# A change to a kernel

A Trainium2 kernel in Tile. Each change is traced through the code before it is run; then its result is given, and at the end why.

## The inputs

From the reference program:

~~~python
D_MODEL = 1024
BATCH = 1
SEQ = 2048
DEPTH = 1
HEAD_DIM = 64
N_HEADS_A = 8
N_KV_A = 2
N_HEADS_B = 8
N_KV_B = 2
WIDTH_A = N_HEADS_A * HEAD_DIM
WIDTH_B = N_HEADS_B * HEAD_DIM
MIX_WIDTH = WIDTH_A + WIDTH_B
Q_BLOCK = 128
WINDOW = 128
GRID_W = 64
ROPE_THETA = 10000.0
EPS = 1e-6
D_FF = ((8 * D_MODEL + 3 * 256 - 1) // (3 * 256)) * 256
IN_COLS = (N_HEADS_A + 2 * N_KV_A + N_HEADS_B + 2 * N_KV_B) * HEAD_DIM
SPLITS = tuple(int(s) for s in np.cumsum([WIDTH_A, N_KV_A * HEAD_DIM, N_KV_A * HEAD_DIM,
                                           WIDTH_B, N_KV_B * HEAD_DIM])[:])
kernel_name = "hybrid_axial_global_windowed_sink_gqa_encoder"
_drawn_inputs = setup_inputs
def setup_inputs(seed: int = 0) -> dict:
    key = jax.random.key(seed)
    ks = jax.random.split(key, 16)
    f32 = jnp.float32
    def gain(k, n):
        return 1.0 + 0.05 * jax.random.normal(k, (DEPTH, n), f32)
    def dense(k, fan_in, fan_out):
        return jax.random.normal(k, (DEPTH, fan_in, fan_out), f32) * fan_in ** -0.5
    return {
        "x": jax.random.normal(ks[0], (BATCH, SEQ, D_MODEL), f32),
        "norm_mix_pre": gain(ks[1], D_MODEL),
        "w_in": dense(ks[2], D_MODEL, IN_COLS),
        "q_norm_a": gain(ks[3], HEAD_DIM),
        "k_norm_a": gain(ks[4], HEAD_DIM),
        "sink_b": 0.5 * jax.random.normal(ks[5], (DEPTH, N_HEADS_B), f32),
        "group_norm_a": gain(ks[6], WIDTH_A),
        "group_norm_b": gain(ks[7], WIDTH_B),
        "w_out": dense(ks[8], MIX_WIDTH, D_MODEL),
        "norm_mix_post": gain(ks[9], D_MODEL),
        "norm_ffn_pre": gain(ks[10], D_MODEL),
        "w_gate": dense(ks[11], D_MODEL, D_FF),
        "w_up": dense(ks[12], D_MODEL, D_FF),
        "w_down": dense(ks[13], D_FF, D_MODEL),
        "norm_ffn_post": gain(ks[14], D_MODEL),
    }
def setup_inputs(seed=0):
    import zlib
    import numpy as np
    out = dict(_drawn_inputs(seed))
    spreads = {}
    factors = {'sink_b': 8.0}
    for name, (base, spread) in spreads.items():
        noise = np.random.default_rng([zlib.crc32(name.encode()), seed]).standard_normal(out[name].shape)
        drawn = base * np.exp(spread * noise) if base else spread * noise
        out[name] = __import__('jax').numpy.asarray(drawn.astype(out[name].dtype))
    for name, factor in factors.items():
        out[name] = (out[name] * factor).astype(out[name].dtype)
    return out
~~~

## The kernel

This version passes the check below. Parts that the changes do not touch are left out, as marked.

~~~python
from contextlib import ExitStack
import numpy as np
import concourse.bass as bass
import concourse.tile as tile
from concourse import mybir
from concourse.masks import make_identity
from concourse._compat import with_exitstack
F32 = mybir.dt.float32
F32R = mybir.dt.float32r
AF = mybir.ActivationFunctionType
ALU = mybir.AluOpType
AX = mybir.AxisListType
PSUM = bass.MemoryType.PSUM
DRAM = bass.MemoryType.DRAM
P = 128
S = 2048
D = 1024
NT = S // P
NK = D // P
HD = 64
DFF = 2816
NFF = DFF // P
CH = 512
NCH = S // CH
TPC = CH // P
EPS = 1e-6
SAFE_SCORE = 40.0
AHEAD = 3
LATE = 2
HP = 0
GAP = 400
LAG = AHEAD + LATE + 7
POOL_KT = tuple(k for k in range(NT) if k not in (7, 14, 15))
DVE_HI = ()
PREP_NS = 500
P1W = 18000
MX_NS = 200
TAILW = 18000
KV_NS = 3500
ES_ROW = 96
B0 = 432
BLAG = 2
PB = 2
GU_ORDER = (1, 6, 2, 7, 5, 4, 3)
FX_P = (1, 6)
W_BUFS = 5
WD_BUFS = 18
TAIL = 3
XR = 3
def f32(ap):
    return ap.bitcast(F32)
def r32(ap):
    return ap.bitcast(F32R)
ROWS = (slice(0, HD), slice(HD, P))
def mix(*streams):
    live = [[0.0, total, gen] for total, gen in streams]
    while live:
        s = min(live, key=lambda e: e[0] / e[1])
        try:
            s[0] += next(s[2])
        except StopIteration:
            live.remove(s)
def chain(*gens):
    for g in gens:
        yield from g
class Layer:
    def __init__(self, ctx, tc, ins, out):
# ... lines 68 to 71 left out
        dram = ctx.enter_context(tc.tile_pool(name="dram", bufs=1, space=DRAM))
        def scratch(name, shape, n):
            return [dram.tile(shape, F32, name=f"{name}{i}") for i in range(n)]
# ... lines 75 to 85 left out
        cp = ctx.enter_context(tc.tile_pool(name="const", bufs=1))
        self.sm = ctx.enter_context(tc.tile_pool(name="small", bufs=3))
        self.ident = cp.tile([P, P], F32, name="ident")
        make_identity(nc, self.ident)
        self.z1 = cp.tile([P, P], F32R, name="z1")
        nc.vector.memset(f32(self.z1)[:, 0:HD], 0.0)
        nc.vector.memset(f32(self.z1)[:, HD:P], 1.0)
        self.ones2 = cp.tile([P, 2], F32, name="ones2")
        nc.vector.memset(self.ones2, 1.0)
        self.mhalf = cp.tile([P, 16], F32, name="mhalf")
        nc.vector.memset(self.mhalf, -0.5)
        self.sink_b = cp.tile([P, 8], F32, name="sink_b")
        self.sink_c = cp.tile([8, 1], F32, name="sink_c")
        self.flag = cp.tile([1, 1], mybir.dt.int32, name="flag")
        self.gg = cp.tile([P, 8], F32, name="gg")
        self.gpre = cp.tile([P, NK], F32, name="gpre")
        self.gf = cp.tile([P, NK], F32, name="gf")
    def pool(self, name, bufs=1, side="left", psum=False):
        kw = {"space": PSUM} if psum else {}
        c = ExitStack()
        p = c.enter_context(self.tc.tile_pool(name=name, bufs=bufs, side=side, reuse_waits="tile", **kw))
        return p, c.close
    def load(self, dst, src, eng=None):
        (eng or self.nc.sync).dma_start(out=dst, in_=src)
    def bcast_row(self, dst, src):
        self.load(dst, src.partition_broadcast(P))
    def rsqrt(self, out, ssq, n, w):
        nc = self.nc
        ms = self.sm.tile([P, 16], F32, tag="ms", name="ms")
        nc.vector.tensor_scalar(ms[:, :w], ssq, 1.0 / n, EPS, op0=ALU.mult, op1=ALU.add)
        nc.gpsimd.tensor_tensor(out, ms[:, :w], self.mhalf[:, :w], op=ALU.pow)
    def bank(self, pool, tag, bufs=1):
        return pool.tile([P, 512], F32, tag=tag, bufs=bufs, name=tag)
    def mm_bank(self):
        return self.bank(self.ps, "mm", 3)
    def run(self):
        nc, tc = self.nc, self.tc
        self.ps, close_ps = self.pool("ps", psum=True)
        self.bp, close_b = self.pool("bp", 2)
        ps_p, close_pp = self.pool("ps_p", psum=True, side="right")
        self.ps_p = ps_p
        self.wp, close_wp = self.pool("wp", 2)
        self.wq, close_wq = self.pool("wq", 1, side="right")
        self.load(self.gpre, self.i["norm_mix_pre"].rearrange("(k p) -> p k", p=P))
        self.xts, self.pre, self.nat = {}, {}, {}
# ... lines 131 to 136 left out
        for g in (self.prep(0), self.prep(1)):
            for _ in g:
                pass
        mix((2 * 15552, self.proj((0, 1))), (24000, self.wait(20000, self.prep(2))))
        for t in range(2, NT):
            b = []
            last = t == NT - 1
            if t == 2:
                b += [self.heads(0), self.late_rope(1), self.heads(1)]
            else:
                if t >= 3 and not last:
                    b += [self.battn(t - 3), self.bfin(t - 3)]
                b += [self.heads(t - 1)]
            b += [self.prep(t + 1)] if t + 1 < NT else []
            if not last:
                b += [self.bmax(t - 2)]
            mix((15552, self.proj((t,))), (P1W, chain(*b)))
        close_wq()
        close_pp()
        close_kv = self.open_kv()
        self.load_kv(0)
        b = [self.battn(NT - 4), self.bfin(NT - 4), self.bmax(NT - 3), self.battn(NT - 3), self.bfin(NT - 3),
             self.heads(NT - 1)]
        for _ in chain(*b):
            pass
        close_wp()
        close_a = self.open_a(False)
        tail = chain(self.bmax(NT - 2), self.battn(NT - 2), self.bfin(NT - 2),
                     self.bmax(NT - 1), self.battn(NT - 1), self.bfin(NT - 1))
        mix((TAILW, tail), (36000, self.take(32 + LAG)), (36000, self.rest_kv()))
        close_b()
        self.rest(close_a, close_kv, close_ps)
        reg = nc.values_load(self.flag[0:1, 0:1], min_val=0, max_val=1)
        with tc.If(reg > 0):
            self.general()
    def general(self):
        self.ps, close_ps = self.pool("ps", psum=True)
        close_kv = self.open_kv()
        for q in range(NT // 4):
            self.load_kv(q)
        close_a = self.open_a(True)
        self.shifts()
        for _ in self.take(32 + LAG):
            pass
        self.rest(close_a, close_kv, close_ps)
    def open_a(self, general):
        self.shifted = general
        self.ap, close_a = self.pool("ap", 2, side="right")
        self.ps_a, self.close_pa = self.pool("ps_a", psum=True, side="right")
        self.stream = self.attn()
        self.unit = 0
        return close_a
    def rest(self, close_a, close_kv, close_ps):
        self.op, close_op = self.pool("op", 2)
        self.load_w_out()
        self.ffn_consts(self.op)
        early = {6 + (i * 8) // 8: i for i in range(8)}
        for t in range(1, NT):
            side = [self.outproj(t - 1)]
            if t in early:
                side.append(self.ffn_prep(early[t], lambda: self.op.tile([P, D], F32, tag="xr", bufs=XR, name="xr"),
                                          lambda: self.bank(self.ps_a, "ow")))
            mix((33000, self.take(32 * t + 32 + LAG)), (11300 + 9 * GAP + 8 * PREP_NS * (len(side) - 1), chain(*side)))
        for _ in self.take(1 << 30):
            pass
        close_a()
        close_kv()
        close_ps()
        self.wg = self.i["w_gate"].rearrange("(k p) n -> p k n", p=P)
        self.wu = self.i["w_up"].rearrange("(k p) n -> p k n", p=P)
        self.fx, close_fx = self.pool("fx", side="right")
        self.ps_g, close_g = self.pool("ps_g", psum=True)
        self.ngu = 0
        for _ in self.outproj(NT - 1):
            pass
        close_op()
        self.close_pa()
        self.fl, close_fl = self.pool("fl")
        self.ps_h, close_h = self.pool("ps_h", psum=True, side="right")
        self.ffn_consts(self.fl)
        NJ = NFF // 2
        for c in range(2):
            X = {}
            def sweep(c=c, X=X):
                for j in range(NJ):
                    yield from self.gate_up(c, j, X, j == 0)
            if c == 0:
                prep = chain(*(self.ffn_prep(t, self.st, self.gu_bank) for t in range(8, NT)))
                mix((NJ * 56 * 648, sweep()), (8 * 9 * PREP_NS, self.wait(3000, prep)))
            else:
                for _ in sweep():
                    pass
        close_fl()
        close_fx()
        self.fd, close_fd = self.pool("fd", side="right")
        self.gfp = self.fd.tile([P, D], F32, tag="gfp", bufs=1, name="gfp")
        self.bcast_row(self.gfp, self.i["norm_ffn_post"])
        self.down()
        close_fd()
        close_h()
        close_g()
    def wait(self, ns, gen):
        yield ns
        yield from gen
    def small_consts(self):
        nc = self.nc
        gains = self.sm.tile([1, 2, HD], F32, tag="gains", bufs=1, name="gains")
        big = self.sm.tile([1, 4], F32, tag="big", bufs=1, name="big")
# ... lines 245 to 258 left out
    def b_consts(self):
        nc, bp = self.nc, self.bp
        self.G = self.wp.tile([P, 2, 2, HD], F32, tag="G", bufs=1, name="G")
# ... lines 262 to 266 left out
        self.band = bp.tile([P, 3 * P], F32, tag="band", bufs=1, name="band")
# ... lines 268 to 272 left out
        self.VB = [bp.tile([P, 2, 2, P], F32R, tag=f"VB{r}", bufs=1, name=f"VB{r}") for r in range(self.NR)]
        self.K2B = [bp.tile([HD + 1, 2, P], F32R, tag=f"K2B{r}", bufs=1, name=f"K2B{r}") for r in range(self.NR)]
# ... lines 275 to 278 left out
        self.va = [self.wp.tile([P, 2, 192], F32R, tag=f"va{r}", bufs=1, name=f"va{r}") for r in range(1)]
        self.K2A = [self.wp.tile([HD + 1, 2, P], F32R, tag=f"K2A{r}", bufs=1, name=f"K2A{r}") for r in range(1)]
# ... lines 281 to 284 left out
    def load_w_in(self, k0, k1):
        nc, wp = self.nc, self.wp
        w_in = self.i["w_in"].rearrange("(k p) n -> p k n", p=P)
        if k0 == 0:
            self.w_hi = self.wq.tile([P, NK, 1536], F32R, tag="w_hi", bufs=1, name="w_hi")
            self.w_lo = self.wq.tile([P, NK, 1536], F32R, tag="w_lo", bufs=1, name="w_lo")
        for k in range(k0, k1):
            for n in range(3):
                raw = self.bp.tile([P, 512], F32, tag=("pf", "ph", "pl")[n], bufs=(2, PB, PB)[n], name="wraw")
                if n < 2:
# ... lines 295 to 297 left out
                    srcs = [raw[:, g * 256:(g + 1) * 256].rearrange("p (q d) -> p q d", d=HD) for g in range(2)]
                else:
                    self.load(raw.rearrange("p (a c) -> p a c", a=2),
                              w_in[:, k].rearrange("p (a c) -> p a c", a=2)[:, :, 512:768])
# ... lines 302 to 307 left out
    def load_x(self, t):
        if t < NT and t not in self.xts:
            if t == 1:
                x_t = self.wp.tile([P, 2, 640], F32, tag="nat", bufs=1, name="x_t")
                x_t = x_t.rearrange("p a b -> p (a b)")[:, 0:D]
            else:
                x_t = self.wp.tile([P, D], F32, tag="x", bufs=1, name="x_t")
            self.load(x_t, self.i["x"][t * P:(t + 1) * P, :])
            self.xts[t] = x_t
    def prep(self, t):
# ... lines 318 to 320 left out
        tab = wp.tile([P, 4, HD], F32, tag="tab", name="tab")
        self.load(tab, self.i["rope"][t * P:(t + 1) * P])
        hl = []
        for h in range(2):
            tp = self.bank(self.ps, "oo", 2) if t == 2 else self.mm_bank()
            for k in range(4):
                nc.tensor.transpose(out=tp[:, k * P:(k + 1) * P],
                                    in_=x_t[:, (h * 4 + k) * P:(h * 4 + k + 1) * P], identity=self.ident)
            xh = wp.tile([P, 4, P], F32R, tag="xh", bufs=4, name="xh")
            xl = wp.tile([P, 4, P], F32R, tag="xl", bufs=4, name="xl")
# ... lines 331 to 335 left out
        ssq = sm.tile([P, 1], F32, tag="ssq", name="ssq")
        nc.scalar.activation(x_t, x_t, AF.Square, accum_out=ssq)
        rstd = sm.tile([P, 2], F32, tag="rstd", name="rstd")
        self.rsqrt(rstd[:, 0:1], ssq, D, 1)
        nc.vector.tensor_scalar(rstd[:, 1:2], rstd[:, 0:1], 0.125, None, op0=ALU.mult)
        TA = wp.tile([P, 2, 2, HD], F32, tag="TA", bufs=2, name="TA")
# ... lines 342 to 344 left out
    def proj(self, tiles):
        nc = self.nc
        pq = {}
        for j, t in enumerate(tiles):
            pq[t] = [self.bank(self.ps_p, "pp", 3) if j == 0 else self.mm_bank() for _ in range(3)]
        for k in range(NK):
            for j, (wn, first, last) in enumerate(((0, True, False), (1, False, False), (0, False, True))):
                w = (self.w_hi, self.w_lo)[wn]
                for t in tiles:
                    lhs = self.pre[t][0][k // 4][j // 2][:, k % 4, :]
                    for n in range(3):
                        nc.tensor.matmul(pq[t][n], lhsT=lhs, rhs=w[:, k, n * 512:(n + 1) * 512],
                                         start=(k == 0 and first), stop=(k == NK - 1 and last))
                    yield 648
        for j, t in enumerate(tiles):
            self.evac(t, pq[t])
            if j == 0:
                self.rope(t)
    def evac(self, t, pq):
        nc = self.nc
        rstd = self.pre[t][1]
        nat = self.wp.tile([P, 2, 640], F32, tag="nat", bufs=1, name="nat")
        kv = pq[2].rearrange("p (a b) -> p a b", a=2)
# ... lines 368 to 378 left out
    def late_rope(self, t):
        self.rope(t)
        return
        yield
    def rope(self, t):
# ... lines 384 to 388 left out
        sq = wp.tile([P, 640], F32, tag="rs", bufs=1, name="sq")
        nc.scalar.activation(sq, a, AF.Square)
        ss = sm.tile([P, 10], F32, tag="ss", name="ss")
        nc.vector.tensor_reduce(ss, sq.rearrange("p (h d) -> p h d", d=HD), axis=AX.X, op=ALU.add)
        f = sm.tile([P, 10], F32, tag="f", name="f")
        self.rsqrt(f, ss, HD, 10)
        res = []
        for grp in (1, 0):
# ... lines 397 to 399 left out
            rc = wp.tile([P, 640], F32, tag=f"rc{grp}", bufs=1, name="rc")
            rs = wp.tile([P, 640], F32, tag="rs", bufs=1, name="rs")
            rc3 = rc.rearrange("p (h d) -> p h d", d=HD)
            rs3 = rs.rearrange("p (h d) -> p h d", d=HD)
            if grp == 0:
                parts = ((slice(0, 8), TA[:, 0, 0, :], TA[:, 0, 1, :]), (slice(8, 10), TA[:, 1, 0, :], TA[:, 1, 1, :]))
            else:
                parts = ((slice(0, 10), tab[:, 2, :], tab[:, 3, :]),)
            for hs, C, Sn in parts:
# ... lines 409 to 412 left out
                nc.vector.tensor_tensor(rs3[:, hs, 32:64], src[:, hs, 0:32],
                                        Sn[:, 32:64].unsqueeze(1).broadcast_to([P, n, 32]), op=ALU.mult)
            nc.vector.tensor_tensor(rc, rc, rs, op=ALU.add)
            res.append(rc3)
        self.roped = res[::-1]
    def heads(self, t):
        nc, wp, bp = self.nc, self.wp, self.bp
        ra, rb = self.roped
        RA = wp.tile([P, 2, 512], F32R, tag="RA", bufs=1, name="RA")
        RB = bp.tile([P, 2, 512], F32R, tag="RB", bufs=3, name="RB")
        tk = self.mm_bank()[:, 0:2 * P].rearrange("p (a c) -> p a c", a=2)
        for j, src in ((1, rb), (0, ra)):
            nc.tensor.transpose(out=tk[:, j, :], in_=src[:, 8:10, :].rearrange("p h d -> p (h d)"),
                                identity=self.ident)
        K1A = wp.tile([P, 2, P], F32R, tag="K1A", bufs=1, name="K1A")
        K2A = self.K2A[0]
        k2b = self.K2B[t % self.NR]
        dst = []
        for s in ((t - 4) // 4, t // 4, (t + 4) // 4):
            pos = t - (4 * s - 1)
            if 0 <= s < NT // 4 and 0 <= pos < 6:
                if s not in self.K1B:
                    self.K1B[s] = bp.tile([P, 2, 6 * P], F32R, tag="K1B", bufs=2, name="K1B")
                dst.append(self.K1B[s][:, :, pos * P:(pos + 1) * P])
        for g in range(2):
            for h in range(2):
                for d in dst:
                    nc.scalar.activation(d[ROWS[h], g, :], tk[ROWS[g], 1, :], AF.Copy)
                nc.scalar.activation(K1A[ROWS[h], g, :], tk[ROWS[g], 0, :], AF.Copy)
            nc.vector.tensor_tensor(k2b[0:HD, g, :], tk[ROWS[g], 1, :], f32(dst[0])[ROWS[g], g, :], op=ALU.subtract)
            nc.vector.tensor_tensor(K2A[0:HD, g, :], tk[ROWS[g], 0, :], f32(K1A)[ROWS[g], g, :], op=ALU.subtract)
        self.load(self.K1D[t // 4][t % 4], f32(K1A))
        self.load(self.K2D[t // 4][t % 4], f32(K2A))
        yield 218
        for src, R in ((rb, RB), (ra, RA)):
            tp = self.mm_bank()
            for p in range(4):
                nc.tensor.transpose(out=tp[:, p * P:(p + 1) * P],
                                    in_=src[:, 2 * p:2 * p + 2, :].rearrange("p h d -> p (h d)"), identity=self.ident)
            for g in range(2):
                nc.scalar.activation(R[ROWS[g], g, :], tp[ROWS[g]], AF.Copy)
                nc.vector.tensor_tensor(R[ROWS[1 - g], g, :], tp[ROWS[g]], f32(R)[ROWS[g], g, :], op=ALU.subtract)
            yield 436
        self.load(self.QA[t], f32(RA))
        self.RB[t] = RB
    def kwin(self, t, kb):
        pos = kb - (4 * (t // 4) - 1)
        return self.K1B[t // 4][:, :, pos * P:(pos + 1) * P]
    def bmax(self, t):
        nc, bp, sm = self.nc, self.bp, self.sm
        RB = self.RB[t]
        R2 = bp.tile([ES_ROW + 2, 2, 512], F32R, tag="R2B", bufs=1, name="R2B")
        for g in range(2):
            self.load(f32(R2)[0:HD, g, :], f32(RB)[ROWS[g], g, :])
        self.R2B[t] = R2
        lo = 1 if t == 0 else 0
        hi = 2 if t == NT - 1 else 3
        n = (hi - lo) * P
        s0 = (t % 4 + lo) * P
        seg = self.K1B[t // 4]
        mx = sm.tile([P, 8], F32, tag="mx", name="mx")
        for h in range(8):
            g, p = h // 4, h % 4
            sc = self.mm_bank()
            nc.tensor.matmul(sc[:, 0:n], lhsT=RB[:, g, p * P:(p + 1) * P], rhs=seg[:, g, s0:s0 + n],
                             start=True, stop=True)
            nc.vector.tensor_tensor_reduce(out=sc[:, 0:n], in0=sc[:, 0:n], in1=self.band[:, lo * P:hi * P],
                                           op0=ALU.add, op1=ALU.max, scale=1.0, scalar=-3.0e38,
                                           accum_out=mx[:, h:h + 1])
            yield 163
        nc.vector.tensor_tensor(mx, mx, self.sink_b, op=ALU.max)
        yield MX_NS
        tp = self.mm_bank()
        nc.tensor.transpose(out=tp[0:8, 0:P], in_=mx, identity=self.ident)
        mr = bp.tile([8, P], F32R, tag="mr", bufs=1, name="mr")
        nc.scalar.activation(mr, tp[0:8, 0:P], AF.Copy, scale=-1.0)
        es = bp.tile([8, P], F32, tag="es", bufs=1, name="es")
        nc.scalar.activation(es, f32(mr), AF.Exp, bias=self.sink_c)
        eh = bp.tile([8, 2, P], F32R, tag="eh", bufs=1, name="eh")
        nc.scalar.activation(eh[:, 0, :], es, AF.Copy)
        nc.vector.tensor_tensor(eh[:, 1, :], es, f32(eh)[:, 0, :], op=ALU.subtract)
        self.load(f32(R2)[HD:HD + 1].rearrange("o g (p c) -> o (g p) c", p=4), f32(mr))
        for j in range(2):
            self.load(f32(R2)[ES_ROW + j:ES_ROW + j + 1].rearrange("o g (p c) -> o (g p) c", p=4), f32(eh)[:, j, :])
        yield 109
    def battn(self, t):
        nc, bp = self.nc, self.bp
        RB, R2 = self.RB.pop(t), self.R2B.pop(t)
        kbs = [kb for kb in (t - 1, t, t + 1) if 0 <= kb < NT]
        units = [(g, kb) for g in range(2) for kb in kbs]
        oT = bp.tile([P, 512], F32, tag="oT", bufs=1, name="oT")
        den = bp.tile([P, 512], F32, tag="den", bufs=1, name="den")
        pend, O = {}, {}
        for u in range(len(units) + BLAG):
            if u < len(units):
                g, kb = units[u]
                sc = self.mm_bank()
                nc.tensor.matmul(sc, lhsT=self.kwin(t, kb)[:, g, :], rhs=RB[:, g, :], start=True, stop=False)
                nc.tensor.matmul(sc, lhsT=self.K2B[kb % self.NR][:, g, :], rhs=R2[0:HD + 1, g, :], start=False, stop=True)
                pf = bp.tile([P, 512], F32, tag="pf", bufs=2, name="pf")
                nc.scalar.activation(pf, sc, AF.Exp)
                if kb != t:
                    sg = 1 if kb > t else -1
                    pv = pf.rearrange("p (h c) -> p h c", h=4)
                    nc.gpsimd.affine_select(out=pv, in_=pv, pattern=[[0, 4], [sg, P]], compare_op=ALU.is_ge,
                                            fill=0.0, base=0, channel_multiplier=-sg)
                ph = bp.tile([P, 512], F32R, tag="ph", bufs=PB, name="ph")
                pl = bp.tile([P, 512], F32R, tag="pl", bufs=PB, name="pl")
                nc.scalar.activation(ph, pf, AF.Copy)
                nc.vector.tensor_tensor(pl, pf, f32(ph), op=ALU.subtract)
                pend[u] = ph, pl
                yield 432 if u >= BLAG else B0
            if u >= BLAG:
                g, kb = units[u - BLAG]
                ph, pl = pend.pop(u - BLAG)
                f, l = kb == kbs[0], kb == kbs[-1]
                if f:
                    O[g] = self.bank(self.ps, "oo", 2)
                V = self.VB[kb % self.NR]
                nc.tensor.matmul(O[g], lhsT=V[:, g, 0, :], rhs=ph, start=f, stop=False)
                nc.tensor.matmul(O[g], lhsT=V[:, g, 1, :], rhs=ph, start=False, stop=False)
                nc.tensor.matmul(O[g], lhsT=V[:, g, 0, :], rhs=pl, start=False, stop=False)
                if l:
                    nc.tensor.matmul(O[g], lhsT=self.z1[ES_ROW:ES_ROW + 2, :], rhs=R2[ES_ROW:ES_ROW + 2, g, :],
                                     start=False, stop=True)
                    nc.scalar.activation(den[ROWS[g]], O[g][HD:P], AF.Copy)
                    nc.scalar.activation(oT[ROWS[g]], O[g][0:HD], AF.Copy)
                yield 648
        self.bend = oT, den
    def bfin(self, t):
        oT, den = self.bend
        for j in range(4):
            self.normalize(oT, den, j)
            yield 200
        self.load(self.OB[t], oT)
    def open_kv(self):
        self.kv, close_kv = self.pool("kv", 2, side="right")
        ap = self.kv
        self.K1 = ap.tile([P, NT, 2, P], F32R, tag="K1", bufs=1, name="K1")
        self.K2 = ap.tile([HD + 1, NT, 2, P], F32R, tag="K2", bufs=1, name="K2")
        self.V = ap.tile([P, NT, 2, 192], F32R, tag="V", bufs=1, name="V")
        self.qt, self.fin = {}, {}
        self.nxy, self.ns = 0, 0
        self.load_q(0)
        return close_kv
    def load_kv(self, q):
        ts = slice(4 * q, 4 * q + 4)
        self.load(f32(self.K1)[:, ts], self.K1D[q].rearrange("t p g c -> p t g c"))
        self.load(f32(self.K2)[:, ts], self.K2D[q].rearrange("t p g c -> p t g c"))
        self.load(f32(self.V)[:, ts], self.VD[q].rearrange("t p g c -> p t g c"))
    def rest_kv(self):
        for q in range(1, NT // 4):
            self.load_kv(q)
            yield KV_NS
    def shifts(self):
        nc, ap, sm = self.nc, self.ap, self.sm
        for t in range(NT):
            RA = [ap.tile([P, 512], F32R, tag="pha", bufs=6, name="RAs") for g in range(2)]
            for g in range(2):
                self.load(f32(RA[g]), self.QA[t][:, g, :])
            mx = sm.tile([P, 8, 4], F32, tag="mx4", name="mx4")
            for h in range(8):
                g, p = h // 4, h % 4
                for q in range(4):
                    sc = self.mm_bank()
                    nc.tensor.matmul(sc.rearrange("p (t c) -> p t c", t=4), lhsT=RA[g][:, p * P:(p + 1) * P],
                                     rhs=self.K1[:, 4 * q:4 * q + 4, g, :], start=True, stop=True)
                    nc.vector.tensor_reduce(mx[:, h, q:q + 1], sc, axis=AX.X, op=ALU.max)
            m1 = sm.tile([P, 8], F32, tag="mx", name="m1")
            nc.vector.tensor_reduce(m1, mx, axis=AX.X, op=ALU.max)
            tp = self.mm_bank()
            nc.tensor.transpose(out=tp[0:8, 0:P], in_=m1, identity=self.ident)
            mr = sm.tile([8, P], F32R, tag="mrs", bufs=1, name="mrs")
            nc.scalar.activation(mr, tp[0:8, 0:P], AF.Copy, scale=-1.0)
            self.load(self.SH[t], f32(mr))
        self.load_shift(0)
    def load_q(self, t):
        if t >= NT or t in self.qt:
            return
        R1 = self.kv.tile([P, 2, 512], F32R, tag="R1", name="R1")
        R2 = self.kv.tile([HD + 1, 2, 512], F32R, tag="R2", name="R2")
        self.load(f32(R1), self.QA[t])
        for g in range(2):
            self.load(f32(R2)[0:HD, g, :], self.QA[t][ROWS[g], g, :])
        self.qt[t] = R1, R2
        if t > 0 and self.shifted:
            self.load_shift(t)
    def load_shift(self, t):
        self.load(f32(self.qt[t][1])[HD:HD + 1].rearrange("o g (p c) -> o (g p) c", p=4),
                  self.SH[t].rearrange("(o h) c -> o h c", o=1))
    def s_bank(self, t):
        if t == 0:
            return self.mm_bank()
        self.ns += 1
        return self.bank(self.ps_a, "a1") if self.ns % 4 == 0 else self.mm_bank()
    def xy_banks(self, t):
        if t == 0:
            return [self.bank(self.ps_a, "a1"), self.bank(self.ps_a, "a2")]
        r = []
        for _ in range(2):
            r.append(self.bank(self.ps_a, "a2") if self.nxy % 3 == 2 else self.bank(self.ps, "oo", 2))
            self.nxy += 1
        return r
    def take(self, stop):
        while self.unit < stop:
            try:
                with self.tc.high_priority(offset=HP):
                    c = next(self.stream)
            except StopIteration:
                return
            yield c
    def normalize(self, o, den, j):
        cs = slice(j * P, (j + 1) * P)
        self.nc.vector.reciprocal(den[:, cs], den[:, cs])
        self.nc.vector.tensor_tensor(o[:, cs], o[:, cs], den[:, cs], op=ALU.mult)
    def attn(self):
        nc, ap = self.nc, self.ap
        units = [(t, g, kt) for t in range(NT) for g in range(2) for kt in range(NT)]
        pend, acc, XY, out, later, norm = {}, {}, {}, {}, {}, {}
        for u in range(len(units) + AHEAD + LATE + 6):
            self.unit = u
            if u < len(units):
                t, g, kt = units[u]
                if g == 0 and kt == 8:
                    self.qt.pop(t - 1, None)
                    self.load_q(t + 1)
                R1, R2 = self.qt[t]
                sc = self.s_bank(t)
                nc.tensor.matmul(sc, lhsT=self.K1[:, kt, g, :], rhs=R1[:, g, :], start=True, stop=False)
                n = HD + 1 if self.shifted else HD
                nc.tensor.matmul(sc, lhsT=self.K2[0:n, kt, g, :], rhs=R2[0:n, g, :], start=False, stop=True)
                nc.scalar.activation(sc, sc, AF.Exp)
                ph = ap.tile([P, 512], F32R, tag="pha", bufs=6, name="pha")
                pl = ap.tile([P, 512], F32R, tag="pla", bufs=4, name="pla")
                if kt in DVE_HI:
                    nc.vector.tensor_copy(ph, sc)
                else:
                    nc.scalar.activation(ph, sc, AF.Copy)
                nc.vector.tensor_tensor(pl, sc, f32(ph), op=ALU.subtract)
                if kt in POOL_KT:
                    a = acc.get((t, g))
                    if a is None:
                        acc[t, g] = ph
                    elif a.dtype == F32R:
                        acc[t, g] = ap.tile([P, 512], F32, tag="acc", name="acc")
                        nc.gpsimd.tensor_tensor(acc[t, g], f32(a), f32(ph), op=ALU.add)
                    else:
                        nc.gpsimd.tensor_tensor(a, a, f32(ph), op=ALU.add)
                pend[u] = ph, pl
                yield 432
            if 0 <= u - AHEAD < len(units):
                t, g, kt = units[u - AHEAD]
                ph, pl = pend.pop(u - AHEAD)
                f, l = kt == 0, kt == NT - 1
                if f:
                    XY[t, g] = self.xy_banks(t)
                X, Y = XY[t, g]
                nc.tensor.matmul(X, lhsT=self.V[:, kt, g, 0:P], rhs=ph, start=f, stop=l)
                nc.tensor.matmul(Y, lhsT=self.V[:, kt, g, HD:192], rhs=pl, start=f, stop=False)
                if kt not in POOL_KT:
                    nc.tensor.matmul(Y, lhsT=self.z1, rhs=ph, start=False, stop=False)
                if l:
                    if g == 0:
                        out[t] = (ap.tile([P, 512], F32, tag="oa", bufs=2, name="oa"),
                                  ap.tile([P, 512], F32, tag="dena", bufs=1, name="dena"))
                    oa = out[t][0]
                    nc.scalar.activation(oa[ROWS[g]], X[HD:P], AF.Copy)
                    nc.vector.tensor_tensor(oa[ROWS[g]], X[0:HD], oa[ROWS[g]], op=ALU.add)
                    later[u + LATE] = t, g
                yield 432
            if u in later:
                t, g = later.pop(u)
                oa, den = out[t]
                X, Y = XY.pop((t, g))
                a = acc.pop((t, g))
                ah = ap.tile([P, 512], F32R, tag="aha", bufs=1, name="aha")
                al = ap.tile([P, 512], F32R, tag="ala", bufs=1, name="ala")
                nc.scalar.activation(ah, a, AF.Copy)
                nc.vector.tensor_tensor(al, a, f32(ah), op=ALU.subtract)
                nc.tensor.matmul(Y, lhsT=self.z1, rhs=ah, start=False, stop=False)
                nc.tensor.matmul(Y, lhsT=self.z1, rhs=al, start=False, stop=True)
                nc.scalar.activation(den[ROWS[g]], Y[HD:P], AF.Copy)
                nc.vector.tensor_tensor(oa[ROWS[g]], Y[0:HD], oa[ROWS[g]], op=ALU.add)
                if g == 1:
                    norm[u + 1] = t, oa, den, 0
                yield 432
            if u in norm:
                t, oa, den, j = norm.pop(u)
                self.normalize(oa, den, j)
                if j < 3:
                    norm[u + 1] = t, oa, den, j + 1
                else:
                    self.fin[t] = oa
    def load_w_out(self):
        nc, op = self.nc, self.op
        self.wo_hi = op.tile([P, 8, D], F32R, tag="wo_hi", bufs=1, name="wo_hi")
        self.wo_lo = op.tile([P, 8, D], F32R, tag="wo_lo", bufs=1, name="wo_lo")
        for j in range(8):
            raw = op.tile([P, D], F32, tag="xr", bufs=XR, name="woraw")
            for h in range(2):
                r0 = 512 * (j // 4) + 256 * h + HD * (j % 4)
                self.load(raw[ROWS[h]], self.i["w_out"][r0:r0 + HD])
            nc.scalar.activation(self.wo_hi[:, j], raw, AF.Copy, scale=self.gg[:, j:j + 1])
            nc.vector.scalar_tensor_tensor(self.wo_lo[:, j], raw, self.gg[:, j:j + 1], f32(self.wo_hi[:, j]),
                                           op0=ALU.mult, op1=ALU.subtract)
    def outproj(self, t):
        nc, op, sm = self.nc, self.op, self.sm
        ob = op.tile([P, 512], F32, tag="ob", bufs=1, name="ob")
        self.load(ob, self.OB[t])
        gs = self.bank(self.ps_a, "ow")
        hl = []
        for j, o in ((1, ob), (0, self.fin.pop(t))):
            h_ = op.tile([P, 512], F32R, tag="oh", name="oh")
            l_ = op.tile([P, 512], F32R, tag="ol", name="ol")
# ... lines 727 to 730 left out
            sq = op.tile([P, 512], F32, tag="sqo", bufs=1, name="sqo")
            nc.scalar.activation(sq, o, AF.Square)
            yield GAP
            rd = op.tile([P, P], F32, tag="rd", bufs=1, name="rd")
            nc.vector.tensor_reduce(rd, sq.rearrange("p (h c) -> p c h", h=4), axis=AX.X, op=ALU.add)
            nc.tensor.matmul(gs[:, 2 * j:2 * j + 2], lhsT=rd, rhs=self.ones2, start=True, stop=True)
            hl.append((h_, l_))
            yield 430
        hl = hl[::-1]
        rg = sm.tile([P, 4], F32, tag="rg", name="rg")
        self.rsqrt(rg, gs[:, 0:4], 512, 4)
        mix_ = op.tile([P, D], F32, tag="mix", bufs=1, name="mix")
        for n in range(2):
            cs = slice(n * 512, (n + 1) * 512)
            for j in range(2):
                h_, l_ = hl[j]
                ps = self.bank(self.ps_a, "ow")
                for p in range(4):
                    pc = slice(p * P, (p + 1) * P)
                    k = 4 * j + p
                    nc.tensor.matmul(ps, lhsT=h_[:, pc], rhs=self.wo_hi[:, k, cs], start=(p == 0), stop=False)
                    yield 216
                    nc.tensor.matmul(ps, lhsT=h_[:, pc], rhs=self.wo_lo[:, k, cs], start=False, stop=False)
                    yield 216
                    nc.tensor.matmul(ps, lhsT=l_[:, pc], rhs=self.wo_hi[:, k, cs], start=False, stop=(p == 3))
                    yield 216
                if j == 0:
                    nc.scalar.activation(mix_[:, cs], ps, AF.Copy, scale=rg[:, 0:1])
                else:
                    nc.vector.scalar_tensor_tensor(mix_[:, cs], ps, rg[:, 2:3], mix_[:, cs],
                                                   op0=ALU.mult, op1=ALU.add)
                yield GAP
        self.load(self.MX[t], mix_)
    def ffn_consts(self, pool):
        self.gpost = pool.tile([P, D], F32, tag="gpost", bufs=1, name="gpost")
        self.bcast_row(self.gpost, self.i["norm_mix_post"])
    def ffn_prep(self, t, tile, bank):
# ... lines 768 to 774 left out
        s2 = sm.tile([P, 2], F32, tag="s2", name="s2")
        r2 = sm.tile([P, 2], F32, tag="r2", name="r2")
# ... lines 777 to 780 left out
        yield PREP_NS
        nc.vector.tensor_tensor(x_t, x_t, m_t, op=ALU.add)
        self.load(self.X2[t], x_t)
        yield PREP_NS
# ... lines 785 to 790 left out
        for s in range(2):
            tp = bank()
            for k in range(4):
                nc.tensor.transpose(out=tp[:, k * P:(k + 1) * P],
# ... lines 795 to 798 left out
        if not late:
            self.load(self.XA[c][q], xv)
            return
        self.load(self.XB[c][q][:, 0], xv[:, 1])
        xo = tile()
        ov = xo.rearrange("p (s k c) -> p s k c", s=2, k=4)
        self.load(ov, self.XA[c][q])
        T = nc.gpsimd.tensor_tensor
# ... lines 807 to 814 left out
    X_SRC = {1: (0, 0), 2: (0, 1), 3: (1, 0), 7: (1, 1), 6: (1, 2), 5: (1, 3), 4: (1, 4)}
    def x_combo(self, c, p):
        nc = self.nc
        pool = self.fx if p in FX_P else self.fl
        xh = pool.tile([P, 4, CH], F32R, tag=f"xh{p}", bufs=1, name=f"xh{p}")
        xl = pool.tile([P, 4, CH], F32R, tag=f"xl{p}", bufs=1, name=f"xl{p}")
        b, s = self.X_SRC[p]
        for h in range(2):
# ... lines 823 to 828 left out
            for q in range(2):
                nc.scalar.activation(hi[:, q], st[:, q], AF.Copy)
                nc.vector.tensor_tensor(lo[:, q], st[:, q], f32(hi[:, q]), op=ALU.subtract)
        return xh, xl
    def st(self):
        return self.fl.tile([P, D], F32, tag="st", bufs=4, name="st")
    def w_load(self, w, j):
        nc, fx = self.nc, self.fx
        raw = fx.tile([P, NK, 2 * P], F32, tag="wraw", bufs=2, name="wraw")
        self.load(raw, w[:, :, 2 * P * j:2 * P * (j + 1)])
        A = {(r, s): raw[:, 4 * s:4 * s + 4, r * P:(r + 1) * P] for r in (0, 1) for s in (0, 1)}
        S = {i: fx.tile([P, 4, P], F32, tag=f"s{i}", bufs=1, name=f"s{i}") for i in range(1, 5)}
        self.sums(nc.gpsimd, S, A[0, 0], A[0, 1], A[1, 0], A[1, 1])
        return {1: A[0, 0], 2: A[0, 1], 3: S[4], 4: A[1, 1], 5: S[1], 6: S[2], 7: S[3]}
    def sums(self, eng, S, a11, a12, a21, a22):
        eng.tensor_tensor(S[1], a21, a22, op=ALU.add)
        eng.tensor_tensor(S[2], S[1], a11, op=ALU.subtract)
        eng.tensor_tensor(S[3], a11, a21, op=ALU.subtract)
        eng.tensor_tensor(S[4], a12, S[2], op=ALU.subtract)
    def gate_up(self, c, j, X, fresh):
        nc, fx = self.nc, self.fx
        gate = {}
        for u, w in enumerate((self.wg, self.wu)):
            ops = self.w_load(w, j)
            o = {}
            def sb(name, bufs):
                return fx.tile([P, CH], F32, tag=f"{name}{u}", bufs=bufs, name=name)
            def done(key, src):
                if u == 0:
                    nc.scalar.activation(o[key], src, AF.Silu)
                    gate[key] = o[key]
                else:
                    eng = nc.vector if key in ("11", "12") else nc.gpsimd
                    eng.tensor_tensor(gate[key], gate[key], src, op=ALU.mult)
            for p in GU_ORDER:
# ... lines 864 to 866 left out
                wh = fx.tile([P, 4, P], F32R, tag="wh", bufs=W_BUFS, name="wh")
                wl = fx.tile([P, 4, P], F32R, tag="wl", bufs=W_BUFS, name="wl")
# ... lines 869 to 899 left out
        S = dict(zip((1, 2, 3, 4), (o["11"], o["12"], o["21"], o["22"])))
# ... lines 901 to 903 left out
    def gu_bank(self):
        self.ngu += 1
        return self.bank(self.ps_g, "gu", 5) if self.ngu % 8 < 5 else self.bank(self.ps_h, "gv", 3)
    NJ = NFF // 2
    B_SRC = {1: (0, 0), 2: (1, 0), 3: (1, 1)}
    def wd_quarter(self, j, r, n):
        st = self.fd.tile([P, CH], F32, tag="wdr", bufs=4, name="wdr")
        f = 2 * j + r
        self.load(st, self.i["w_down"][f * P:(f + 1) * P, n * CH:(n + 1) * CH])
        return st
    def wd_combo(self, p, j):
# ... lines 915 to 917 left out
        elif p == 5:
            src = self.T[j] = fd.tile([P, CH], F32, tag=f"T{j}", bufs=1, name=f"T{j}")
# ... lines 920 to 929 left out
        wh = fd.tile([P, CH], F32R, tag="wdh", bufs=WD_BUFS, name="wdh")
        wl = fd.tile([P, CH], F32R, tag="wdl", bufs=WD_BUFS, name="wdl")
# ... lines 932 to 934 left out
    def a_combo(self, p, c, j):
        nc, fd = self.nc, self.fd
        st = fd.tile([P, CH], F32, tag="ar", bufs=3, name="ar")
        self.load(st, self.AC[c][j][:, p - 1])
        ah = fd.tile([P, CH], F32R, tag="ah", bufs=4, name="ah")
        al = fd.tile([P, CH], F32R, tag="al", bufs=4, name="al")
        nc.scalar.activation(ah, st, AF.Copy)
        nc.vector.tensor_tensor(al, st, f32(ah), op=ALU.subtract)
        return ah, al
    def down_product(self, p, c, W, last=False):
        nc = self.nc
        acc = [self.gu_bank() for _ in range(4)]
# ... lines 947 to 962 left out
    def down(self):
        nc, fd = self.nc, self.fd
        self.T, W = {}, {}
        C = [[fd.tile([P, 4, CH], F32, tag=f"C{c}{i}", bufs=1, name=f"C{c}{i}") for i in range(4)] for c in range(2)]
        V = nc.vector.tensor_tensor
        for p in (1, 5, 6, 7, 4):
# ... lines 969 to 985 left out
            W = {}
# ... lines 987 to 993 left out
        W = {}
# ... lines 995 to 1000 left out
    def finish(self, t, y0, y1):
        nc, fd, sm = self.nc, self.fd, self.sm
        x_t = fd.tile([P, D], F32, tag="x2", bufs=2, name="x2f")
        self.load(x_t, self.X2[t])
        sq = sm.tile([P, 2], F32, tag="fsq", name="fsq")
        s1 = sm.tile([P, 1], F32, tag="fs1", name="fs1")
        r = sm.tile([P, 1], F32, tag="fr", name="fr")
        for n, y in enumerate((y0, y1)):
            junk = fd.tile([P, CH], F32, tag="junk", bufs=1, name="junkf")
# ... lines 1010 to 1018 left out
def encoder_layer(ctx: ExitStack, tc: tile.TileContext, ins, out):
    Layer(ctx, tc, ins, out).run()
_INS = ["x", "norm_mix_pre", "w_in", "q_norm_a", "k_norm_a", "sink_b", "group_norm_a", "group_norm_b", "w_out",
        "norm_mix_post", "norm_ffn_pre", "w_gate", "w_up", "w_down", "norm_ffn_post"]
def rope_tables():
    rows = S // 64
    row = np.repeat(np.arange(rows, dtype=np.float32), 64)
    col = np.tile(np.arange(64, dtype=np.float32), rows)
# ... lines 1027 to 1036 left out
def kernel(**inputs):
# ... lines 1038 to 1045 left out
    for name in _INS + ["rope"]:
        a = arrays[f"in_{name}_dram"]
        args[name] = nc.dram_tensor(f"in_{name}_dram", a.shape, mybir.dt.from_np(a.dtype), kind="ExternalInput").ap()
    out = nc.dram_tensor("out_0_dram", (S, D), F32, kind="ExternalOutput").ap()
# ... lines 1050 to 1054 left out
~~~

## The check

Each version is built for the chip and then run in the instruction-level simulator with its race detector on. The run must end, and the outputs must be finite and agree with the reference within bounds. A version can fail by a data race, a semaphore race, a deadlock, NaN or inf, wrong values, a read of memory that it has not written, or a refusal by the build. The simulator fills memory that was never written with NaN and refuses most reads of bytes that still belong to an earlier tile. Tile gives a tile its slot at its first write; tiles of one tag take their slots in the order in which the code first writes them, while other ready work may be reordered; a deadlock over slots is found when the kernel is built. The race detector takes semaphore waits and drains, with what follows from them, as order. Queue order serves between TensorE's matmuls and transposes, except in the row-tile case below; on another engine it does not order a compute instruction's write after an earlier compute instruction's read, whatever the distance. It also counts as data races, when nothing orders them, two engines on one PSUM bank and 32-partition quadrant, reads included; two matmuls from different row tiles of one tiling mode into one bank and quadrant; and two Pool instructions in which different Q7 cores both read or both write the same 16 partitions, the cores being counted from each operand's start partition. A wait on an engine's compute instruction covers its earlier compute instructions. Most reads of SBUF or PSUM bytes last written under another tensor's name are refused, padding included.

## Change 1, to the kernel above

~~~diff
--- before.py
+++ after.py
@@ -36,6 +36,8 @@
 P1W = 18000
 MX_NS = 200
 TAILW = 18000
+EARLY = 12
+EARLY_NS = 3000
 KV_NS = 3500
 ES_ROW = 96
 B0 = 432
@@ -153,17 +155,17 @@
             mix((15552, self.proj((t,))), (P1W, chain(*b)))
         close_wq()
         close_pp()
-        close_kv = self.open_kv()
+        close_kv = self.open_kv(False)
         self.load_kv(0)
-        b = [self.battn(NT - 4), self.bfin(NT - 4), self.bmax(NT - 3), self.battn(NT - 3), self.bfin(NT - 3),
-             self.heads(NT - 1)]
-        for _ in chain(*b):
-            pass
+        b = chain(self.battn(NT - 4), self.bfin(NT - 4), self.bmax(NT - 3), self.battn(NT - 3),
+                  self.heads(NT - 1), self.bfin(NT - 3))
+        mix((24000, b), (24000, self.wait(EARLY_NS, self.take(EARLY))))
+        self.load_kv(NT // 4 - 1)
         close_wp()
-        close_a = self.open_a(False)
+        self.ap, close_a = self.pool("ap", 2, side="right")
         tail = chain(self.bmax(NT - 2), self.battn(NT - 2), self.bfin(NT - 2),
                      self.bmax(NT - 1), self.battn(NT - 1), self.bfin(NT - 1))
-        mix((TAILW, tail), (36000, self.take(32 + LAG)), (36000, self.rest_kv()))
+        mix((TAILW, tail), (36000, self.take(32 + LAG)))
         close_b()
         self.rest(close_a, close_kv, close_ps)
         reg = nc.values_load(self.flag[0:1, 0:1], min_val=0, max_val=1)
@@ -171,21 +173,14 @@
             self.general()
     def general(self):
         self.ps, close_ps = self.pool("ps", psum=True)
-        close_kv = self.open_kv()
+        close_kv = self.open_kv(True)
         for q in range(NT // 4):
             self.load_kv(q)
-        close_a = self.open_a(True)
+        self.ap, close_a = self.pool("ap", 2, side="right")
         self.shifts()
         for _ in self.take(32 + LAG):
             pass
         self.rest(close_a, close_kv, close_ps)
-    def open_a(self, general):
-        self.shifted = general
-        self.ap, close_a = self.pool("ap", 2, side="right")
-        self.ps_a, self.close_pa = self.pool("ps_a", psum=True, side="right")
-        self.stream = self.attn()
-        self.unit = 0
-        return close_a
     def rest(self, close_a, close_kv, close_ps):
         self.op, close_op = self.pool("op", 2)
         self.load_w_out()
@@ -545,7 +540,11 @@
             self.normalize(oT, den, j)
             yield 200
         self.load(self.OB[t], oT)
-    def open_kv(self):
+    def open_kv(self, general):
+        self.shifted = general
+        self.ps_a, self.close_pa = self.pool("ps_a", psum=True, side="right")
+        self.stream = self.attn()
+        self.unit = 0
         self.kv, close_kv = self.pool("kv", 2, side="right")
         ap = self.kv
         self.K1 = ap.tile([P, NT, 2, P], F32R, tag="K1", bufs=1, name="K1")
@@ -553,21 +552,21 @@
         self.V = ap.tile([P, NT, 2, 192], F32R, tag="V", bufs=1, name="V")
         self.qt, self.fin = {}, {}
         self.nxy, self.ns = 0, 0
+        self.kv_done = set()
         self.load_q(0)
         return close_kv
     def load_kv(self, q):
+        if q in self.kv_done:
+            return
+        self.kv_done.add(q)
         ts = slice(4 * q, 4 * q + 4)
         self.load(f32(self.K1)[:, ts], self.K1D[q].rearrange("t p g c -> p t g c"))
         self.load(f32(self.K2)[:, ts], self.K2D[q].rearrange("t p g c -> p t g c"))
         self.load(f32(self.V)[:, ts], self.VD[q].rearrange("t p g c -> p t g c"))
-    def rest_kv(self):
-        for q in range(1, NT // 4):
-            self.load_kv(q)
-            yield KV_NS
     def shifts(self):
         nc, ap, sm = self.nc, self.ap, self.sm
         for t in range(NT):
-            RA = [ap.tile([P, 512], F32R, tag="pha", bufs=6, name="RAs") for g in range(2)]
+            RA = [self.kv.tile([P, 512], F32R, tag="pha", bufs=6, name="RAs") for g in range(2)]
             for g in range(2):
                 self.load(f32(RA[g]), self.QA[t][:, g, :])
             mx = sm.tile([P, 8, 4], F32, tag="mx4", name="mx4")
@@ -601,9 +600,9 @@
         self.load(f32(self.qt[t][1])[HD:HD + 1].rearrange("o g (p c) -> o (g p) c", p=4),
                   self.SH[t].rearrange("(o h) c -> o h c", o=1))
     def s_bank(self, t):
+        self.ns += 1
         if t == 0:
-            return self.mm_bank()
-        self.ns += 1
+            return self.bank(self.ps_a, "ow") if self.ns % 2 == 0 else self.mm_bank()
         return self.bank(self.ps_a, "a1") if self.ns % 4 == 0 else self.mm_bank()
     def xy_banks(self, t):
         if t == 0:
@@ -626,7 +625,7 @@
         self.nc.vector.reciprocal(den[:, cs], den[:, cs])
         self.nc.vector.tensor_tensor(o[:, cs], o[:, cs], den[:, cs], op=ALU.mult)
     def attn(self):
-        nc, ap = self.nc, self.ap
+        nc = self.nc
         units = [(t, g, kt) for t in range(NT) for g in range(2) for kt in range(NT)]
         pend, acc, XY, out, later, norm = {}, {}, {}, {}, {}, {}
         for u in range(len(units) + AHEAD + LATE + 6):
@@ -636,14 +635,17 @@
                 if g == 0 and kt == 8:
                     self.qt.pop(t - 1, None)
                     self.load_q(t + 1)
+                if t == g == 0 and kt % 4 == 0 and kt < 8:
+                    self.load_kv(kt // 4)
+                    self.load_kv(kt // 4 + 1)
                 R1, R2 = self.qt[t]
                 sc = self.s_bank(t)
                 nc.tensor.matmul(sc, lhsT=self.K1[:, kt, g, :], rhs=R1[:, g, :], start=True, stop=False)
                 n = HD + 1 if self.shifted else HD
                 nc.tensor.matmul(sc, lhsT=self.K2[0:n, kt, g, :], rhs=R2[0:n, g, :], start=False, stop=True)
                 nc.scalar.activation(sc, sc, AF.Exp)
-                ph = ap.tile([P, 512], F32R, tag="pha", bufs=6, name="pha")
-                pl = ap.tile([P, 512], F32R, tag="pla", bufs=4, name="pla")
+                ph = self.kv.tile([P, 512], F32R, tag="pha", bufs=6, name="pha")
+                pl = self.kv.tile([P, 512], F32R, tag="pla", bufs=4, name="pla")
                 if kt in DVE_HI:
                     nc.vector.tensor_copy(ph, sc)
                 else:
@@ -654,7 +656,7 @@
                     if a is None:
                         acc[t, g] = ph
                     elif a.dtype == F32R:
-                        acc[t, g] = ap.tile([P, 512], F32, tag="acc", name="acc")
+                        acc[t, g] = self.kv.tile([P, 512], F32, tag="acc", name="acc")
                         nc.gpsimd.tensor_tensor(acc[t, g], f32(a), f32(ph), op=ALU.add)
                     else:
                         nc.gpsimd.tensor_tensor(a, a, f32(ph), op=ALU.add)
@@ -673,8 +675,8 @@
                     nc.tensor.matmul(Y, lhsT=self.z1, rhs=ph, start=False, stop=False)
                 if l:
                     if g == 0:
-                        out[t] = (ap.tile([P, 512], F32, tag="oa", bufs=2, name="oa"),
-                                  ap.tile([P, 512], F32, tag="dena", bufs=1, name="dena"))
+                        out[t] = (self.ap.tile([P, 512], F32, tag="oa", bufs=2, name="oa"),
+                                  self.ap.tile([P, 512], F32, tag="dena", bufs=1, name="dena"))
                     oa = out[t][0]
                     nc.scalar.activation(oa[ROWS[g]], X[HD:P], AF.Copy)
                     nc.vector.tensor_tensor(oa[ROWS[g]], X[0:HD], oa[ROWS[g]], op=ALU.add)
@@ -685,8 +687,8 @@
                 oa, den = out[t]
                 X, Y = XY.pop((t, g))
                 a = acc.pop((t, g))
-                ah = ap.tile([P, 512], F32R, tag="aha", bufs=1, name="aha")
-                al = ap.tile([P, 512], F32R, tag="ala", bufs=1, name="ala")
+                ah = self.ap.tile([P, 512], F32R, tag="aha", bufs=1, name="aha")
+                al = self.ap.tile([P, 512], F32R, tag="ala", bufs=1, name="ala")
                 nc.scalar.activation(ah, a, AF.Copy)
                 nc.vector.tensor_tensor(al, a, f32(ah), op=ALU.subtract)
                 nc.tensor.matmul(Y, lhsT=self.z1, rhs=ah, start=False, stop=False)
~~~

### Trace

1. Hunks in order.
 - New constants `EARLY = 12`, `EARLY_NS = 3000`.
 - `run`: `open_kv(False)`. The chain puts `heads(NT - 1)` before `bfin(NT - 3)` and is mixed with `take(EARLY)`. `load_kv(NT // 4 - 1)` follows, and `rest_kv` leaves the second mix. Only the `ap` pool is opened after `close_wp()`.
 - `general`: `open_kv(True)`, then `ap`. `open_a` is gone.
 - `open_kv`: now opens `ps_a` (tags a1, a2, ow) and makes the stream.
 - `load_kv`: a `kv_done` guard.
 - `shifts`: tag pha in `self.kv`.
 - `s_bank`: for t == 0 it alternates ow and mm.
 - `attn`: pha, pla and acc come from `self.kv`; oa, dena, aha and ala from `self.ap`. K/V loads sit at kt 0 and 4.

2. PSUM banks. At `open_kv`, `ps` holds mm x3 and oo x2, which is 5 banks. `close_pp()` has freed the three pp banks. `ps_a` takes a1, a2 and ow, which makes 8 in all. That fits exactly.

3. SBUF in the early window. wq held w_hi and w_lo at 8 * 1536 * 4 = 49152 bytes each, 98304 in total. The new kv pool per partition:
 - K1: 16 * 2 * 128 * 4 = 16384
 - K2: 16384
 - V: 16 * 2 * 192 * 4 = 24576
 - R1 and R2, two slots each: 2 * 4096 + 2 * 4096 = 16384
 - pha: 6 * 2048 = 12288
 - pla: 4 * 2048 = 8192
 - acc: 2 * 2048 = 4096

 The sum is 98304, exactly what `close_wq()` freed on the right side. No growth beyond that, and kv lies on bytes last written as w_hi and w_lo.

4. Do early units touch `self.ap`, which does not exist until after `close_wp()`? The uses are at `if l:` (kt == 15, reached at u = 18) and in `later` (u = 20). The early part stops near u = 12, so no. Lookup through `self.ap` happens at use, after the pool is opened.

5. Moved `heads(NT - 1)`. `battn(13)` runs before it and needs kb 12, 13 and 14. `bfin(13)` reads only `self.bend`, which `heads` does not alter. In `heads(15)`, s = 3 gives pos 15 - 11 = 4, in range; s = 2 gives pos 8, out of range. RB has 3 slots, and RB[15] takes that of RB[12], already popped by `battn(12)`. This holds.

6. Which K/V quarters are written before early units read them? Before the mix, `load_kv(0)` runs. In `attn`, the line `if t == g == 0 and kt % 4 == 0 and kt < 8:` fires at kt = 0 (quarters 0 and 1) and kt = 4 (quarters 1 and 2), with repeats dropped by `kv_done`. So quarters 0, 1 and 2, meaning kt 0 to 11, are loaded from the stream. Their sources K1D and K2D were written by `heads(0)` to `heads(11)`, traced long before; the VD writes are not among the printed lines. Quarter 3 is loaded only by `self.load_kv(NT // 4 - 1)`, after the mix.

7. Where does `take(12)` stop? The loop is `while self.unit < stop:` around `next(self.stream)`, and `self.unit = u` is set at the top of the stream's loop body, before the score part.
 - u = 0: `unit` = 0, scores of kt 0, yield. The test 0 < 12 continues.
 - u = 3: the score yield, then the AV yield for unit 0. Two trips from here on.
 - u = 11: the score yield for kt 11. Test 11 < 12. AV yield for unit 8. Test 11 < 12 again, so `next` is called once more.
 - That call finds `u in later` and `u in norm` false, goes round to u = 12, sets `self.unit = 12`, and executes unit (0, 0, 12) up to its `yield 432`. Only then does 12 < 12 fail.

 So 13 score parts are emitted, the last with kt = 12.

8. What does that last part read? `nc.tensor.matmul(sc, lhsT=self.K1[:, kt, g, :], ...)` and `lhsT=self.K2[0:n, kt, g, :]` with kt = 12 read K1[:, 12] and K2[:, 12]. These belong to quarter 3, slice 12:16. Could a load have come first? At kt = 12, `kt < 8` is false. The mix runs both streams to exhaustion and nothing in the b chain calls `load_kv`. `open_kv` itself loads only Q. So quarter 3's DMA is traced after the read.

9. Could scheduling save it? Dependencies follow tracing order: the later DMA into K1[:, 12:16] is a write after that read and must wait for it. The read has no earlier writer of those bytes under the name K1. The tile already has its slot through `load_kv(0)`, so nothing stalls either. Hoisting the load ahead of the matmul would break the dependency, so every schedule reads first.

10. What do the bytes hold? By step 3 they lie in space last written as w_hi or w_lo, thus under another tensor's name. If the layout left any byte untouched it would be unwritten. Either way it is a read of memory K1 has not written, met before any output comparison.

11. Remaining places. After the mix, units 13 to 15 and the V reads of kt 12 and up follow `load_kv(3)`, so only unit 12's K reads are exposed; its V read comes at u = 15. In `general`, all four quarters load before any take, so that branch is clean. `s_bank` at t = 0 uses ow while a1 and a2 hold X and Y; `outproj`, the other printed ow user, comes later. `shifts` and `attn` both use pha with 6 bufs and one shape. No operand changes to an engine that may not access it.

12. Weighing. The fault of steps 7 to 9 is certain and comes early: the take runs one score part past the quarters loaded. No other fault was found. The forecast is a read of K1 and K2 tile 12 before anything has been written there, refused by the simulator.

Verdict before the run: it reads memory that it has not written, or goes out of bounds (chance of passing: 4 in 100).

### Result

The version read memory that it had not written, or went out of bounds.

~~~text
RuntimeError: Attempt to read data for sbuf tensor K1_4910 (id: 710) accessed memory that's potentially conflicting with
  - w_hi_231 (line 284, id: 18)
~~~

## Trying a fix

Steps 7 to 10 found this fault: K1_4910 is the K1 tile read at kt = 12, and w_hi_231 is the earlier owner of those bytes. Quarter 3 includes `heads(NT - 1)` output from the same mix, so the repair tried here shortens the take rather than load sooner.

~~~diff
--- before.py
+++ after.py
@@ -37,5 +37,5 @@
 MX_NS = 200
 TAILW = 18000
-EARLY = 12
+EARLY = 11
 EARLY_NS = 3000
 KV_NS = 3500
~~~

With `EARLY = 11` the call that leaves u = 10 enters u = 11, emits the scores of kt 11 and ends the take. That is 12 score parts, all within quarters 0 to 2; kt 12 follows `load_kv(NT // 4 - 1)`. No pool size or bank count changes. The build already accepted nearly this order. What remains is a race or wrong value later, hidden so far by the stopped run, but the bank and slot uses recount cleanly. Chance of passing: 88 in 100.

The patched version passed the check.

The run confirms that the take may end at kt 11; the patched version was not run on a chip. The patch cures the fault and moves two parts out of the mix with the chain: the score part of kt 12 and the AV part of kt 8, which the calls at u = 11 and after it had emitted there. Another place is the test in `take`, though that shifts other takes too. Widening `kt < 8` would not serve: quarter 3's load would be traced before `heads(NT - 1)` writes its part.

## Why change 1 failed

The deciding rule comes from the code's trace order and the message: a load traced after a read is not its source. Before the change `rest_kv` shared the mix, and quarter 3 came at about 7000 of its weight against about 9072 for the stream's kt 12. A chip would be harmed: the score would multiply leftover weights, giving wrong attention (not run).

The trace in hindsight. Steps 7 and 8 decided it: 13 score parts, the last with kt = 12, and its quarter not yet loaded. Step 11 is false in "the other printed ow user": the `ffn_prep` lambda in `rest` also uses `self.bank(self.ps_a, "ow")`, though it too comes after the t = 0 units. The sums of steps 2 and 3 recount to 8 banks and 98304 bytes. Step 3's placing of kv over w_hi and w_lo was an inference; the message confirms it for K1 and w_hi. Step 6 is loose in "quarters 0, 1 and 2, meaning kt 0 to 11, are loaded from the stream": quarter 0 is loaded by `self.load_kv(0)` in `run`, and `kv_done` drops the stream's call for it; the coverage of kt 0 to 11 stands. Step 6 notes that the VD writes are not printed. The passing run of the patched version settles the remaining units of this schedule in the simulator only.

To carry over. When a generator is advanced by a count set inside it, run the stopping test at its last trip, and check that each part it has emitted by then, the extra one included, has its loads traced before it.
